# A change to a kernel

A Trainium2 kernel in raw Bass. Each change is traced through the code before it is run; then its result is given, and at the end why.

## The inputs

From the reference program:

~~~python
D_MODEL = 1024
BATCH = 1
SEQ = 256
DEPTH = 1
N_META = 16
EPS = 1e-6
SB_HEADS = 8
SB_HEAD_DIM = D_MODEL // 16
SB_WIDTH = SB_HEADS * SB_HEAD_DIM
SB_BLOCK = 128
GLA_HEADS = 4
GLA_DV = D_MODEL // 8
GLA_DK = GLA_DV // 2
GLA_WIDTH = GLA_HEADS * GLA_DV
GLA_KW = GLA_HEADS * GLA_DK
GLA_GATE_RANK = 16
GLA_TAU = 16.0
GLA_CHUNK = 64
MIX_WIDTH = SB_WIDTH + GLA_WIDTH
IN_SPLITS = [SB_WIDTH, SB_WIDTH, SB_WIDTH, GLA_KW, GLA_KW, GLA_WIDTH, GLA_WIDTH, GLA_GATE_RANK]
IN_COLS = sum(IN_SPLITS)
PEER_HEADS = 8
PEER_NKEYS = 128
PEER_TOPK = 16
PEER_QDIM = 128
PEER_HALF = PEER_QDIM // 2
N_EXPERTS = PEER_NKEYS * PEER_NKEYS
PEER_BLOCK = 256
N_HEADS = 8
HEAD_DIM = 128
ATTN_WIDTH = N_HEADS * HEAD_DIM
N_IDX_HEADS = 8
IDX_DIM = 64
TOPK_MAX = 256
CONV_WIDTH = D_MODEL
CONV_K = 3
D_FF = ((8 * D_MODEL // 3 + 255) // 256) * 256
Q_BLOCK = 128
IDX_SCALE = (N_IDX_HEADS ** -0.5) * (IDX_DIM ** -0.5)
PROJ_WIDTH = int(sum(_PROJ_SIZES))
_drawn_inputs = setup_inputs
def setup_inputs(seed=0):
    out = dict(first_inputs(seed))
    for name, value in second_inputs(seed + 1).items():
        if name != "x":
            out[name + "_2"] = value
    return out
def setup_inputs(seed=0):
    import zlib
    import numpy as np
    out = dict(_drawn_inputs(seed))
    spreads = {}
    factors = {'norm_ffn_g_2': 4.068, 'norm_final_g_2': 2.824}
    for name, (base, spread) in spreads.items():
        noise = np.random.default_rng([zlib.crc32(name.encode()), seed]).standard_normal(out[name].shape)
        drawn = base * np.exp(spread * noise) if base else spread * noise
        out[name] = __import__('jax').numpy.asarray(drawn.astype(out[name].dtype))
    for name, factor in factors.items():
        out[name] = (out[name] * factor).astype(out[name].dtype)
    return out
~~~

## The kernel

This version passes the check below. Parts that the changes do not touch are left out, as marked.

~~~python
import math
from contextlib import ExitStack
import numpy as np
import concourse.bass as bass
from concourse import mybir
F32 = mybir.dt.float32
F32R = mybir.dt.float32r
BF16 = mybir.dt.bfloat16
U32 = mybir.dt.uint32
ALU = mybir.AluOpType
ACT = mybir.ActivationFunctionType
AX = mybir.AxisListType
P = 128
D = 1024
C = D // P
META = 16
REAL = 256
T = META + REAL
# ... lines 19 to 22 left out
SUB = 16
SUBS = REAL // SUB
KEY_BUFS = 4
CLAMP = 40.0
PH, NKEYS, TOPK = 8, 128, 16
SLOTS = PH * TOPK
GROUP = 8
HALF_KEYS = NKEYS // 2
HEADS, HEAD_DIM = 8, 128
IDX_HEADS, IDX_DIM = 8, 64
KEEP = min(256, T // 4)
IDX_SCALE = (IDX_HEADS ** -0.5) * (IDX_DIM ** -0.5)
CONV_K = 3
D_FF = ((8 * D // 3 + 255) // 256) * 256
FF = D_FF // P
NEG = -(2.0 ** 100)
TAKEN = -(2.0 ** 127)
COLS = 128
BLOCK = 1024
RING = 4
# ... lines 43 to 50 stand in the diff
        first[name] = at
        at += n
    return first, dict(counts), at
FIRST, COUNT, BLOCKS = stages()
SMALL = {}
_at = 0
for _name, _n in (("glr", C * GLA_RANK), ("meta_2", C * META), ("gate_up", GLA_HEADS * GLA_DK), ("norm1", C), ("norm2", C),
                  ("norm_f", C), ("norm_mix", C), ("norm_ffn", C), ("norm_final", C), ("sb_norm", 4),
                  ("gla_norm", 4), ("b_gate", 2), ("conv", CONV_K * C)):
    SMALL[_name] = (_at, _n)
    _at += _n
SMALL_COLS = _at
KEYS_COLS = PH * NKEYS
KIWI_COLS = C * (2 * IDX_DIM + IDX_HEADS)
# ... lines 65 to 72 stand in the diff
def build(nc, stream, small_dram, keys_dram, kiwi_dram, x_dram, out_dram):
    with ExitStack() as ctx:
        def sb(name, shape, dt=F32):
            return ctx.enter_context(nc.sbuf_tensor(name, shape, dt))
        def sem(name):
            return ctx.enter_context(nc.semaphore(name))
        ps = ctx.enter_context(nc.psum_tensor("ps", [P, 8, 512], F32))
        work = sb("work", [P, NKEYS * REAL])
# ... lines 81 to 86 left out
        small = sb("small", [P, SMALL_COLS])
# ... lines 88 to 90 left out
        iota = sb("iota", [P, NKEYS])
        onehot1 = sb("onehot1", [P, 2, 3, HALF_KEYS, GROUP], BF16)
        onehot2 = sb("onehot2", [P, 2, NKEYS, GROUP], BF16)
        iota_rows = sb("iota_rows", [P, NKEYS, GROUP], BF16)
# ... lines 95 to 101 left out
        def view(name):
            at, n = SMALL[name]
            return small[:, at:at + n]
# ... lines 105 to 108 left out
        def carve(sizes):
            at, parts = 0, {}
# ... lines 111 to 143 left out
        act_store = work[:, :].rearrange("p (i t) -> p i t", i=NKEYS)
# ... lines 145 to 152 left out
        assert base <= NKEYS * REAL
        qp = route["qp"].rearrange("p (h t) -> p h t", h=PH)
        sc = route["sc"].rearrange("p (c n) -> p c n", c=16)
        two = carve([("feat2", 60 * T), ("v2", 3 * D), ("kidup", T), ("wi", 16), ("score", 2 * T),
                     ("rel", 2 * T), ("selb", 2 * T), ("top8", 16), ("vis", 144), ("lm", 2 * T), ("pr", 2 * T),
                     ("stat", 4 * 16), ("pT", 2 * W), ("ya", C * REAL), ("yc", C * REAL),
                     ("yco", C * REAL)])
        kiwi_w = two["ya"][:, 0:KIWI_COLS].rearrange("p (c n) -> p c n", c=C)
        feat2 = two["feat2"].rearrange("p (n t) -> p n t", n=60)
        v2 = two["v2"].rearrange("p (k n) -> p k n", k=3)
        score = two["score"].rearrange("p (t n) -> p t n", t=2)
        rel = two["rel"].rearrange("p (t n) -> p t n", t=2)
        selb = two["selb"].rearrange("p (t n) -> p t n", t=2)
        lm = two["lm"].rearrange("p (t n) -> p t n", t=2)
        pr = two["pr"].rearrange("p (t n) -> p t n", t=2)
        pT = two["pT"].rearrange("p (t n) -> p t n", t=2)
# ... lines 169 to 175 stand in the diff
        outT = ffa["outT"].rearrange("p (c t) -> p c t", c=C)
        sq_late = work[:, NKEYS * REAL - C * T:]
        landed = [sem(f"landed{i}") for i in range(RING)]
        block_begun, w_hi_ready, w_lo_ready = sem("block_begun"), sem("w_hi_ready"), sem("w_lo_ready")
        x_hi_ready, x_lo_ready = sem("x_hi_ready"), sem("x_lo_ready")
# ... lines 181 to 184 left out
        vec_step, act_step, pool_step = sem("vec_step"), sem("act_step"), sem("pool_step")
# ... lines 186 to 210 left out
        kiwi_ready, kiwi_taken, idx_ready, idx_taken, selected = (
            sem(n) for n in ("kiwi_ready", "kiwi_taken", "idx_ready", "idx_taken", "selected"))
        logits_ready, masked_ready, probs_ready, probs_scaled, probs_turned, turned_taken = (
            sem(n) for n in ("logits_ready", "masked_ready", "probs_ready", "probs_scaled",
                             "probs_turned", "turned_taken"))
        attn_ready, attn_taken, conv_ready, sigmoid_ready, conv_gated, mixed_ready = (
            sem(n) for n in ("attn_ready", "attn_taken", "conv_ready", "sigmoid_ready", "conv_gated",
# ... lines 218 to 220 left out
        X_MIX = (ACTS0 + NKEYS) // 2
        X_CONV, X_ATTN, X_MIXED, X_FFN = X_MIX + 1, X_MIX + 2, X_MIX + 3, X_MIX + 4
        HIDDEN0 = 2 * (X_FFN + 1)
        def split_hi(act, b, turn=None):
# ... lines 225 to 230 left out
            nc.scalar.activation(w_hi[:, k, :], ring[:, k, :], ACT.Copy).then_inc(w_hi_ready, 1)
# ... lines 232 to 238 left out
        def operand_hi(act, n, src, ready, value, each=1, halves=(0, 1)):
            tokens = src.shape[2]
            for half in halves:
                if ready is not None:
                    act.wait_ge(ready, value + each * half)
                c = slice(4 * half, 4 * half + 4)
                nc.scalar.activation(x_parts[tokens][0][:, c, :], src[:, c, :], ACT.Copy).then_inc(x_hi_ready, 1)
        def operand_lo(dve, n, src, halves=(0, 1)):
            tokens = src.shape[2]
            for half in halves:
                dve.wait_ge(x_hi_ready, 2 * n + half + 1)
                c = slice(4 * half, 4 * half + 4)
                nc.vector.tensor_tensor(x_parts[tokens][1][:, c, :], src[:, c, :],
                                        x_parts[tokens][0][:, c, :].bitcast(F32),
                                        ALU.subtract).then_inc(x_lo_ready, 1)
# ... lines 254 to 258 left out
        def tile_is_taken(eng, g):
            eng.wait_ge(tile_taken[g % BANKS], g // BANKS + 1)
        def tiles_are_taken(eng, g):
            for bank in range(BANKS):
                eng.wait_ge(tile_taken[bank], (g - bank + BANKS - 1) // BANKS)
# ... lines 264 to 269 left out
        def _(sp):
# ... lines 271 to 273 left out
            sp.dma_start(small[:, :], small_dram).then_inc(small_landed, 16)
# ... lines 275 to 290 left out
        def _(pool):
# ... lines 292 to 298 left out
            g.iota(iota[:, :], [[1, NKEYS]], base=0, channel_multiplier=0,
# ... lines 300 to 308 left out
            for name, fill, off in (("keep", 0.0, 0), ("hide", NEG, -1)):
                for at, n in ((0, 2 * P), (2 * P, P)):
                    v = one[name][:, at:at + n]
                    g.affine_select(out=v, in_=v, compare_op=ALU.is_ge, fill=fill, base=off,
# ... lines 313 to 321 left out
                                pattern=[[-size, groups], [-1 if name == "bdtri" else 0, inner]],
                                channel_multiplier=1).then_inc(consts, 1)
            pool.wait_ge(y_ready, 1)
            g.memset(two["vis"], 0.0).then_inc(pool_step, 1)
            pool.wait_ge(pool_step, 4)
# ... lines 327 to 334 stand in the diff
            mm = nc.tensor.matmul
            def norm(k, sq, tokens):
                for c in range(C):
                    if c % 2 == 0:
# ... lines 339 to 345 left out
            def column_block(b, g, tokens, turn=0, tile_turn=None, owed=False, operand=None):
                parts_ready(b, turn)
                bank_is_free(pe, g, tile_turn)
                k, (xh, xl), out = b % RING, x_parts[tokens], bank_of(g)[:, 0:tokens]
                for c in range(C):
                    if operand is not None and c % 4 == 0:
                        pe.wait_ge(x_lo_ready, 2 * operand + c // 4 + 1)
                    w = w_hi[:, k, c * P:(c + 1) * P]
                    i = mm(out, w, xh[:, c, :], start=c == 0, stop=False)
                    if c == 0:
                        i.then_inc(block_begun, 1)
                    i = mm(out, w, xl[:, c, :], start=False, stop=False)
                    if c == 0 and owed:
                        i.then_inc(block_begun, 1)
                for c in range(C):
                    last = mm(out, w_lo[:, k, c * P:(c + 1) * P], xh[:, c, :], start=False, stop=c == C - 1)
                last.then_inc(tile_ready, 1)
            def columns(name, tokens, operand, owed=False):
                b0, g0, n = FIRST[name], TILE0[name], COUNT[name]
                looped = n // RING if n > 4 * RING else 0
                if looped:
                    operand_ready(operand)
                    with pe.Fori(0, looped) as i:
                        for k in range(RING):
                            column_block(b0 + k, g0 + k, tokens, i, i)
                for k in range(looped * RING, n):
                    column_block(b0 + k, g0 + k, tokens, owed=owed and k == 0, operand=operand if k == 0 else None)
            def value_blocks(name, between=None):
                xh, xl = x_parts[T]
                for n in range(COUNT[name] // 2):
# ... lines 376 to 378 left out
                    for j in range(3):
                        bank_is_free(pe, g + j)
                        out = bank_of(g + j)[:, 0:2 * COLS].rearrange("p (k n) -> p k n", k=2)
                        at = META + (j - 1) * P if j else 0
# ... lines 383 to 416 left out
            def head_scores(h):
                rows = slice(64 * (h % 2), 64 * (h % 2) + 64)
# ... lines 419 to 425 left out
            def suffix_sums(h):
                pe.wait_ge(sp_ready, h + 1)
                if h < 8:
# ... lines 429 to 436 left out
                    at = P - META - META * h
# ... lines 438 to 478 left out
            for i in range(SUBS):
                for j in range(2):
                    n = 2 * i + j
                    pe.wait_ge(k_decayed, n + 1)
                    for e in range(2):
                        h = 2 * j + e
                        rows = slice(64 * e, 64 * e + 64)
                        q, k = qt[rows, j, SUB * i:SUB * i + SUB], kt[rows, n % KEY_BUFS, :]
                        at = 256 * j + SUB * i
# ... lines 488 to 514 left out
            tiles_are_taken(pe, TILE0["expert_u"])
            for h in range(PH):
                if h >= 2:
                    pe.wait_ge(key_scores_taken, 2 * (h - 1))
                for half in range(2):
                    rows = slice(64 * half, 64 * half + 64)
# ... lines 521 to 524 left out
            b0, g0 = FIRST["expert_u"], TILE0["expert_u"]
# ... lines 526 to 542 left out
            with pe.Fori(16, 32) as i:
                for k in range(RING):
                    column_block(b0 + k, g0 + k, REAL, i, i)
                    if k % 2:
                        gate_tables(i * 2 + (k // 2 - 32), k // 2, 4)
            tiles_are_taken(pe, TILE0["w_in_2_features"])
# ... lines 549 to 568 left out
            b0 = FIRST["expert_v"]
            with pe.Fori(0, 16) as i:
                for k in range(RING):
                    row_block(b0 + k, i, ACTS0 + k)
                    if k % 2:
                        gate_tables(i * 2 + (32 + k // 2), k // 2, 0)
            with pe.Fori(16, 32) as i:
                for k in range(RING):
                    row_block(b0 + k, i, ACTS0 + k)
            close_sums()
            sq = sq_late.rearrange("p (c t) -> p c t", c=C)
# ... lines 580 to 586 stand in the diff
                mm(ps[:, 4, 0:T], kiwi_w[:, c, 0:P], xn[:, c, :], start=c == 0, stop=c == C - 1)
            for t in range(2):
                for c in range(C):
# ... lines 590 to 642 stand in the diff
            columns("w_gate_up_2", REAL, X_FFN)
            open_sums()
            b0, turns = FIRST["w_down_2"], FF // RING
            with pe.Fori(0, turns) as i:
                for k in range(RING):
                    row_block(b0 + k, i, HIDDEN0 + k)
            for k in range(turns * RING, FF):
                row_block(b0 + k, 0, HIDDEN0 + k)
# ... lines 651 to 653 left out
        def _(act):
            a = nc.scalar.activation
            steps = [0]
            def link(ins):
                steps[0] += 1
                ins.then_inc(act_step, 1)
                act.wait_ge(act_step, steps[0])
            def square(src, sq, piece):
                c = slice(2 * piece, 2 * piece + 2)
                a(sq[:, c, :], src[:, c, :], ACT.Square).then_inc(squares_ready, 1)
            def root(k):
                nc.scalar.preload_act_table_set("sqrt_and_others")
# ... lines 666 to 668 left out
            def take(g, out, tokens, turn=0, rows=P):
                act.wait_ge(tile_ready, turn + g + 1)
                a(out, bank_of(g)[0:rows, 0:tokens], ACT.Copy).then_inc(tile_taken[g % BANKS], 1)
            def ahead(b, turn=None):
                split_hi(act, b + LEAD, turn)
            def value_tiles(name, out):
                for n in range(COUNT[name] // 2):
                    ahead(FIRST[name] + 2 * n)
                    ahead(FIRST[name] + 2 * n + 1)
                    for j in range(n % 2, 3, 2):
                        take(TILE0[name] + 3 * n + j, out[:, j, 2 * COLS * n:2 * COLS * (n + 1)], 2 * COLS)
# ... lines 680 to 687 left out
            a(one["glrT"][0:GLA_RANK, :], ps[0:GLA_RANK, 6, 0:T], ACT.Copy).then_inc(glr_taken, 1)
# ... lines 689 to 735 left out
            for n in range(2 * SUBS):
                i, j = n // 2, n % 2
                seen = META + P * (1 + (i >= SUBS // 2))
# ... lines 739 to 741 left out
                a(ke[:, n % KEY_BUFS, 0:seen], nb[:, j, 0:seen], ACT.Exp,
# ... lines 743 to 745 left out
            a(A0[0:META, :, :].rearrange("p (j e) t -> p e j t", e=2),
              ps[0:META, 0:2, :].rearrange("p e (j t) -> p e j t", j=2), ACT.Copy).then_inc(gla_meta_taken, 1)
            act.wait_ge(sb_mixed, 1)
            operand_hi(act, 1, mix, None, 0, halves=(0,))
# ... lines 750 to 752 left out
            operand_hi(act, 1, mix, None, 0, halves=(1,))
            for n in range(8):
                ahead(FIRST["w_out"] + n)
                if n % 2:
                    tile_is_taken(act, TILE0["w_out"] + n - 1)
                    tile_is_taken(act, TILE0["w_out"] + n)
                    square(res[:, :, META:], tokens_of(sq1, REAL), n // 2)
            root(1)
            operand_hi(act, 2, tokens_of(sq1, REAL), normed, 6, 2)
            for h in range(PH):
                ahead(FIRST["w_peer_q"] + h)
                take(TILE0["w_peer_q"] + h, qp[:, h, :], REAL)
            for n in range(2 * PH):
                h, half = n // 2, n % 2
                act.wait_ge(key_scores_ready, n + 1)
                a(sc[:, h:h + 9:8, half * P:half * P + P],
                  ps[:, 4 + 2 * (h % 2) + half, 0:2 * P].rearrange("p (t k) -> p t k", t=2),
                  ACT.Copy).then_inc(key_scores_taken, 1)
            b0, g0 = FIRST["expert_u"], TILE0["expert_u"]
            def experts(first, last):
                with act.Fori(first, last) as i:
                    for k in range(RING):
                        ahead(b0 + k, i)
# ... lines 776 to 784 stand in the diff
            a(slots[:, 3:5, :].rearrange("p j (t n) -> p t j n", t=2),
              ps[:, 4:6, P:3 * P].rearrange("p t (j n) -> p t j n", j=2), ACT.Copy).then_inc(slots_taken, 1)
            experts(16, 32)
            def row_operand(src, b, turn=None):
                ahead(b, turn)
                k = b % RING
                a(x_hi[:, k * REAL:(k + 1) * REAL], src, ACT.Copy).then_inc(x_hi_ready, 1)
            b0 = FIRST["expert_v"]
            for half in range(2):
                act.wait_ge(gates_applied, 32 * (half + 1))
                with act.Fori(16 * half, 16 * half + 16) as i:
                    for k in range(RING):
                        row_operand(act_store[:, i * RING + k, :], b0 + k, i)
# ... lines 798 to 800 left out
            act.dma_start(two["ya"][:, 0:KIWI_COLS], kiwi_dram).then_inc(kiwi_landed, 16)
            for piece in range(4):
                act.wait_ge(residual, piece + 1)
                square(res[:, :, META:], sq_r, piece)
            root(2)
            for piece in range(4):
                act.wait_ge(normed, 4 * 2 + piece + 1)
                square(res, sq, piece)
# ... lines 809 to 830 stand in the diff
                act.wait_ge(masked_ready, n + 1)
                if n >= 2:
                    act.wait_ge(probs_turned, n - 1)
                a(pr[:, n % 2, 0:seen], lm[:, n % 2, 0:seen], ACT.Exp, bias=stat[:, 16 + n:17 + n],
                  accum_out=stat[:, 32 + n:33 + n]).then_inc(probs_ready, 1)
            def turned(n):
                t = n // 8
# ... lines 838 to 860 stand in the diff
            operand_hi(act, X_MIXED, ya, mixed_ready, 1)
            for n in range(8):
                ahead(FIRST["w_out_2"] + n)
                if n % 2:
                    tile_is_taken(act, TILE0["w_out_2"] + n - 1)
                    tile_is_taken(act, TILE0["w_out_2"] + n)
                    square(res[:, :, META:], sq_r, n // 2)
            root(4)
            operand_hi(act, X_FFN, tokens_of(sq_late, REAL), normed, 4 * 4 + 2, 2)
            b0, g0 = FIRST["w_gate_up_2"], TILE0["w_gate_up_2"]
            def gate_tiles(turn=None):
                t = 0 if turn is None else turn
                for k in range(RING):
                    ahead(b0 + k, t)
                    if k < 2:
                        g = g0 + k
# ... lines 877 to 881 left out
            with act.Fori(1, FF // 2) as i:
                gate_tiles(i)
            tiles_are_taken(act, g0 + 2 * FF)
            b0 = FIRST["w_down_2"]
            with act.Fori(0, FF // RING) as i:
                for k in range(RING):
                    row_operand(hidden[:, i * RING + k, :], b0 + k, i)
            for n in range(FF // RING * RING, FF):
                row_operand(hidden[:, n, :], b0 + n)
# ... lines 891 to 895 left out
        def _(dve):
            v = nc.vector
            steps = [0]
            def link(ins):
                steps[0] += 1
                ins.then_inc(vec_step, 1)
                dve.wait_ge(vec_step, steps[0])
            tt, ts, stt = v.tensor_tensor, v.tensor_scalar, v.scalar_tensor_tensor
            def norm(k, src, gain, dst):
                n = T if k in (0, 3) else REAL
                at = SMALL[gain][0]
                dve.wait_ge(sum_ready, k + 1)
                ts(var[:, 0:n], ps[:, norm_bank(k), 0:n], 1.0 / D, EPS, ALU.mult, ALU.add).then_inc(var_ready, 1)
# ... lines 909 to 914 left out
            def take(g, out, tokens, turn=0, rows=P):
                dve.wait_ge(tile_ready, turn + g + 1)
                v.tensor_copy(out, bank_of(g)[0:rows, 0:tokens]).then_inc(tile_taken[g % BANKS], 1)
# ... lines 918 to 920 left out
            def ahead(b, turn=None):
                split_lo(dve, b + LEAD, turn)
            def value_tiles(name, out):
                for n in range(COUNT[name] // 2):
                    ahead(FIRST[name] + 2 * n)
                    ahead(FIRST[name] + 2 * n + 1)
                    for j in range(1 - n % 2, 3, 2):
                        take(TILE0[name] + 3 * n + j, out[:, j, 2 * COLS * n:2 * COLS * (n + 1)], 2 * COLS)
# ... lines 929 to 938 left out
            for j in range(2):
                ts(gx[:, j, :], ps[:, 4 + j, 0:T], small[:, bg + j:bg + j + 1], None, ALU.add).then_inc(gate_biased, 1)
            tiles_are_taken(dve, 16)
            for h in range(8):
                rows = slice(64 * (h % 2), 64 * (h % 2) + 64)
                i = v.tensor_copy(kbd[rows, h // 2, META * h:META * h + META], feat[rows, 4 + h // 2, 0:META])
                link(i) if h < 7 else i.then_inc(kbd_ready, 1)
            def scaled(n):
                if n < 8:
                    dve.wait_ge(z_ready, n + 1)
                    stt(zm[:, n, :], ps[:, 5 + n % 2, 0:W], SB_DIM ** -0.5, one["hide"], ALU.mult,
                        ALU.add).then_inc(z_taken, 1)
                else:
                    dve.wait_ge(z0_ready, 1)
                    ts(zm[:, n, 0:REAL], ps[:, 4, 0:REAL], SB_DIM ** -0.5, None, ALU.mult).then_inc(z0_taken, 1)
            def softplus(n, cols):
# ... lines 955 to 957 left out
                stt(sp_[:, n % 2, 0:cols], zm[:, n, 0:cols], 0.0, soft[:, n % 2, 0:cols], ALU.max,
                    ALU.add).then_inc(sp_ready, 1)
            def log_weight(n, cols):
                dve.wait_ge(s_ready, n + 1)
                bank = 4 if n == 8 else 7
                tt(zm[:, n, 0:cols], zm[:, n, 0:cols], ps[:, bank, 0:cols], ALU.subtract).then_inc(d_ready, 1)
# ... lines 964 to 982 left out
            tt(one["vbd"], ps[:, 6, :], one["bdm"], ALU.mult).then_inc(vbd_ready, 1)
# ... lines 984 to 993 left out
            ts(dq, dq, -CLAMP, CLAMP, ALU.max, ALU.min).then_inc(q_exp_in, 1)
            def head_variance(k, width):
                dve.wait_ge(head_sum, k + 1)
                ts(rh[:, k, :].rearrange("p (b n) -> p b n", b=2), ps[:, 4:6, :], 1.0 / width, EPS, ALU.mult,
                   ALU.add).then_inc(head_var, 1)
            def head_norm(k, gain, bank):
                dve.wait_ge(head_rooted, k + 1)
                link(v.reciprocal(rh[:, k, :], rh[:, k, :]))
                at = SMALL[gain][0]
# ... lines 1003 to 1010 left out
            stt(qt, feat[:, 8:10, META:], GLA_DK ** -0.5, dq, ALU.mult, ALU.mult).then_inc(q_decayed, 1)
            head_variance(0, SB_DIM)
            for n in range(2 * SUBS):
                i, j = n // 2, n % 2
                seen = META + P * (1 + (i >= SUBS // 2))
# ... lines 1016 to 1018 left out
                stt(kt[:, n % KEY_BUFS, 0:seen], ke[:, n % KEY_BUFS, 0:seen], math.exp(CLAMP),
                    feat[:, 10 + j, 0:seen], ALU.min, ALU.mult).then_inc(k_decayed, 1)
            dve.wait_ge(k_used, 2 * SUBS)
            for h in range(GLA_HEADS):
                tt(A[:, h, :], ps[:, 4 + h, 0:W], one["keep"], ALU.mult).then_inc(gla_masked, 1)
# ... lines 1024 to 1028 left out
            tt(mix[:, 4:8, :], mix[:, 4:8, :], sil, ALU.mult).then_inc(gla_mixed, 1)
            operand_lo(dve, 1, mix, halves=(1,))
            def add_tiles(name):
                for n in range(8):
# ... lines 1033 to 1035 left out
                    tt(res[:, n, META:], res[:, n, META:], bank_of(g)[:, 0:REAL], ALU.add).then_inc(
# ... lines 1037 to 1042 left out
            R = route
# ... lines 1044 to 1050 left out
            rows = {k: R[k].rearrange("p (c k) -> p c k", c=16) for k in ("tv", "pos", "ix")}
            cand = R["cand"].rearrange("p (a b) -> p a b", a=TOPK)
            b0 = FIRST["expert_u"]
# ... lines 1054 to 1066 left out
            tt(gate, tv, tv[:, :, 0:1].broadcast_to([P, 16, TOPK]), ALU.subtract).then_inc(tops_shifted, 1)
# ... lines 1068 to 1092 left out
            tt(gate, gate, R["rsum"].unsqueeze(2).broadcast_to([P, 16, TOPK]), ALU.mult).then_inc(routed, 1)
            def onehots(n, k, tokens, half):
# ... lines 1095 to 1098 left out
                tt(matched, first, spread(3, HALF_KEYS), ALU.is_equal).then_inc(keys_matched, 1)
# ... lines 1100 to 1104 left out
            def apply_gates(n, k, tokens, half, bank0):
# ... lines 1106 to 1108 left out
                tt(h, h, g, ALU.mult).then_inc(gates_applied, 1)
            def row_operand(src, n, b, turn=None):
# ... lines 1111 to 1113 left out
                tt(x_lo[:, part], src, x_hi[:, part].bitcast(F32), ALU.subtract).then_inc(x_lo_ready, 1)
# ... lines 1115 to 1120 left out
            link(tt(gate_f, gate_rest, slots[:, 1, :], ALU.subtract))
            link(v.tensor_copy(slots[:, 2, :], gate_f))
            bv = FIRST["expert_v"]
            for half in range(2):
                n0, bank0 = 32 * half, 4 - 4 * half
                tiles_are_taken(dve, TILE0["expert_u"] + HALF_KEYS * (half + 1))
                def turn_of_four(turn):
                    t = 0 if turn is None else turn
                    for k in range(RING):
                        if half:
                            row_operand(act_store[:, t * RING + k, :], ACTS0 + k, bv + k, t)
                        else:
                            ahead(b0 + HALF_KEYS + k, t)
                        at = t * (2 * GROUP) + GROUP * (k // 2)
                        if k % 2 == 0:
                            onehots(t * 2 + (n0 + k // 2), k // 2, bass.ds(at, GROUP), half)
                        elif turn is not None or k > 1:
                            apply_gates(t * 2 + (n0 + k // 2 - 1), 1 - k // 2, bass.ds(at - GROUP, GROUP), half, bank0)
                turn_of_four(None)
                with dve.Fori(1, 16) as i:
                    turn_of_four(i)
                apply_gates(n0 + 31, 1, slice(REAL - GROUP, REAL), half, bank0)
            with dve.Fori(16, 32) as i:
                for k in range(RING):
                    row_operand(act_store[:, i * RING + k, :], ACTS0 + k, bv + k, i)
            def add_sums(n):
                dve.wait_ge(y_ready, n)
                for m in range(4):
                    r = res[:, 2 * m:2 * m + 2, META:]
                    tt(r, r, ps[:, 4 + m, :].rearrange("p (c t) -> p c t", c=2), ALU.add).then_inc(residual, 1)
            add_sums(1)
            link(v.tensor_copy(res[:, :, 0:META], meta_2))
            dve.wait_ge(residual, 4)
            norm(2, res[:, :, META:], "norm_f", res[:, :, META:])
# ... lines 1155 to 1173 stand in the diff
                       ALU.mult).then_inc(idx_taken, 1)
                    dve.wait_ge(idx_taken, n + 1)
                    if h:
# ... lines 1177 to 1200 stand in the diff
                    link(v.match_replace(out=s, in_to_replace=top8[:, 0:8], in_values=s, imm_value=TAKEN))
# ... lines 1202 to 1207 stand in the diff
                seen = META + P * (t + 1)
                dve.wait_ge(logits_ready, n + 1)
# ... lines 1210 to 1216 stand in the diff
                seen = META + P * (n // 8 + 1)
                dve.wait_ge(probs_ready, n + 1)
                link(v.reciprocal(stat[:, 48 + n:49 + n], stat[:, 32 + n:33 + n]))
                m = pr[:, n % 2, 0:seen]
# ... lines 1221 to 1232 stand in the diff
                dve.wait_ge(tile_ready, g + 1)
                tt(yc[:, n, :], bank_of(g)[:, 0:REAL], feat2[:, GA + n, META:], ALU.mult).then_inc(
                    tile_taken[g % BANKS], 1)
            tiles_are_taken(dve, TILE0["w_out_2"])
            for half in range(2):
                c = slice(4 * half, 4 * half + 4)
                tt(ya[:, c, :], yc[:, c, :], yco[:, c, :], ALU.add).then_inc(mixed_ready, 1)
            operand_lo(dve, X_MIXED, ya)
            add_tiles("w_out_2")
            norm(4, res[:, :, META:], "norm_ffn", tokens_of(sq_late, REAL))
            operand_lo(dve, X_FFN, tokens_of(sq_late, REAL))
            b0, g0 = FIRST["w_gate_up_2"], TILE0["w_gate_up_2"]
            with dve.Fori(0, FF // 2) as i:
                for k in range(RING):
                    ahead(b0 + k, i)
                    if k > 1:
                        g = g0 + k
                        dve.wait_ge(tile_taken[(g - 2) % BANKS], i + ((g - 2) // BANKS + 1))
                        dve.wait_ge(tile_ready, i * RING + (g + 1))
                        tt(hidden[:, i * 2 + (k - 2), :], bank_of(g)[:, 0:REAL], sg[:, k - 2, :],
                           ALU.mult).then_inc(tile_taken[g % BANKS], 1)
            b0 = FIRST["w_down_2"]
            with dve.Fori(0, FF // RING) as i:
                for k in range(RING):
                    row_operand(hidden[:, i * RING + k, :], HIDDEN0 + k, b0 + k, i)
            for n in range(FF // RING * RING, FF):
                row_operand(hidden[:, n, :], HIDDEN0 + n, b0 + n)
# ... lines 1260 to 1262 left out
def columns_to_blocks(w):
    n = w.shape[1]
    return w.reshape(C, P, n // COLS, COLS).transpose(2, 1, 0, 3).reshape(n // COLS, P, BLOCK)
def rows_to_blocks(w):
    return w.reshape(-1, P, BLOCK)
def kernel(**inputs):
# ... lines 1269 to 1271 left out
    w1, w2 = a["w_in"][0], a["w_in_2"][0]
    o1 = np.cumsum([0, 512, 512, 512, 256, 256, 512, 512, 16])
    o2 = np.cumsum([0, 1024, 1024, 1024, 512, 64, 8, 1024, 1024, 1024, 1024, 1024])
    def cut(w, o, *ids):
        return np.concatenate([w[:, o[i]:o[i + 1]] for i in ids], axis=1)
    gate = a["w_gate_2"][0].reshape(D, FF // 2, 1, 2 * COLS)
    up = a["w_up_2"][0].reshape(D, FF // 2, 1, 2 * COLS)
    gate_up = np.concatenate([gate, up], axis=2).reshape(D, 2 * D_FF)
    stream = np.concatenate([
        columns_to_blocks(cut(w1, o1, 0, 1, 3, 4, 6)),
        columns_to_blocks(cut(w1, o1, 2, 5)),
        columns_to_blocks(a["w_out"][0]),
# ... lines 1284 to 1291 stand in the diff
        columns_to_blocks(gate_up),
        rows_to_blocks(a["w_down_2"][0]),
    ], axis=0)
    assert stream.shape == (BLOCKS, P, BLOCK)
    def features(w):
        return w.reshape(C, P, -1).transpose(1, 0, 2).reshape(P, -1)
    ki, wi = cut(w2, o2, 4), cut(w2, o2, 5)
    keys = np.concatenate([a["sub_keys1"][0].transpose(2, 0, 1), a["sub_keys2"][0].transpose(2, 0, 1)])
    parts = {
        "glr": features(cut(w1, o1, 7)), "meta_2": features(a["meta_tokens_2"].T),
# ... lines 1302 to 1307 left out
        "conv": a["conv_w_2"][0].reshape(CONV_K * C, P).T,
    }
    small = np.concatenate([parts[k].reshape(P, n) for k, (_, n) in SMALL.items()], axis=1)
    tokens = np.concatenate([a["meta_tokens"], a["x"][0]])
    arrays = {"stream": stream, "small": np.ascontiguousarray(small),
# ... lines 1313 to 1319 left out
    build(nc, dram["stream"], dram["small"], dram["keys"], dram["kiwi"], dram["tokens"], out)
# ... lines 1321 to 1323 left out
~~~

## The check

Each version is built for the chip and then run in the instruction-level simulator with its race detector on. The run must end, and the outputs must be finite and agree with the reference within bounds. A version can fail by a data race, a semaphore race, a deadlock, NaN or inf, wrong values, a read of memory that it has not written, or a refusal by the build. The simulator fills memory that was never written with NaN and refuses most reads of bytes that still belong to an earlier tile. The race detector takes semaphore waits and drains, with what follows from them, as order. Queue order serves between TensorE's matmuls and transposes, except in the row-tile case below; on another engine it does not order a compute instruction's write after an earlier compute instruction's read, whatever the distance. It also counts as data races, when nothing orders them, two engines on one PSUM bank and 32-partition quadrant, reads included; two matmuls from different row tiles of one tiling mode into one bank and quadrant; and two Pool instructions in which different Q7 cores both read or both write the same 16 partitions, the cores being counted from each operand's start partition. A wait on an engine's compute instruction covers its earlier compute instructions. Most reads of SBUF or PSUM bytes last written under another tensor's name are refused, padding included.

## Change 1, to the kernel above

~~~diff
--- before.py
+++ after.py
@@ -43,8 +43,8 @@
 LEAD = 2
 def stages():
     counts = [("w_in_features", 16), ("w_in_values", 8), ("w_out", 8), ("w_peer_q", 8),
-              ("expert_u", NKEYS), ("expert_v", NKEYS), ("w_in_2_features", 60),
-              ("w_in_2_values", 8), ("w_conv_out_2", 8), ("w_attn_out_2", 8), ("w_out_2", 8),
+              ("expert_u", NKEYS), ("expert_v", NKEYS), ("w_in_2_features", 44),
+              ("w_in_2_values", 8), ("w_in_2_gates", 16), ("w_conv_out_2", 8), ("w_attn_out_2", 8), ("w_out_2", 8),
               ("w_gate_up_2", 2 * D_FF // COLS), ("w_down_2", D_FF // COLS)]
     first, at = {}, 0
     for name, n in counts:
@@ -65,8 +65,8 @@
 TILE0 = {}
 _at = 0
 for _name, _n in (("w_in_features", 16), ("w_in_values", 12), ("w_out", 8), ("w_peer_q", 8),
-                  ("expert_u", NKEYS), ("w_in_2_features", 60), ("w_in_2_values", 12),
-                  ("w_conv_out_2", 8), ("w_attn_out_2", 8), ("w_out_2", 8), ("w_gate_up_2", 2 * FF)):
+                  ("expert_u", NKEYS), ("w_in_2_features", 44), ("w_in_2_values", 12),
+                  ("w_in_2_gates", 16), ("w_conv_out_2", 8), ("w_attn_out_2", 8), ("w_out_2", 8), ("w_gate_up_2", 2 * FF)):
     TILE0[_name] = _at
     _at += _n
 BANKS = 4
@@ -169,7 +169,7 @@
         ya = two["ya"].rearrange("p (c t) -> p c t", c=C)
         yc = two["yc"].rearrange("p (c t) -> p c t", c=C)
         yco = two["yco"].rearrange("p (c t) -> p c t", c=C)
-        KF, CU, CC, QF, CB, GA, GB, QI = range(0, 64, 8)
+        QI, CU, CC, CB, KF, QF, GA, GB = 0, *range(4, 60, 8)
         ffa = carve([("ffa", FF * REAL), ("sg", 2 * REAL), ("outT", C * REAL)])
         hidden = ffa["ffa"].rearrange("p (n t) -> p n t", n=FF)
         sg = ffa["sg"].rearrange("p (n t) -> p n t", n=2)
@@ -327,8 +327,10 @@
             g.affine_select(out=two["vis"], in_=two["vis"], compare_op=ALU.is_ge, fill=NEG, base=META,
                             pattern=[[-1, META + P]], channel_multiplier=1).then_inc(vis_ready, 1)
             pool.wait_ge(sigmoid_ready, 1)
-            tiles_are_taken(pool, TILE0["w_conv_out_2"] + 8)
-            g.tensor_tensor(yco, yco, feat2[:, GB:GB + 8, META:], ALU.mult).then_inc(conv_gated, 1)
+            for n in range(C):
+                tile_is_taken(pool, TILE0["w_conv_out_2"] + n)
+                g.tensor_tensor(yco[:, n, :], yco[:, n, :], feat2[:, GB + n, META:],
+                                ALU.mult).then_inc(conv_gated, 1)
         CONSTS = 12
         @block.tensor
         def _(pe):
@@ -580,7 +582,9 @@
             sq_r = sq_late[:, 0:C * REAL].rearrange("p (c t) -> p c t", c=C)
             norm(2, sq_r, REAL)
             norm(3, sq, T)
-            columns("w_in_2_features", T, X_MIX)
+            b0, g0 = FIRST["w_in_2_features"], TILE0["w_in_2_features"]
+            for n in range(4):
+                column_block(b0 + n, g0 + n, T, operand=X_MIX if n == 0 else None)
             xn = tokens_of(sq_late, T)
             pe.wait_ge(kiwi_landed, 16)
             for c in range(C):
@@ -590,53 +594,73 @@
                     last = mm(ps[:, 5, 8 * t:8 * t + 8], xn[:, c, META + P * t:META + P * t + P],
                               kiwi_w[:, c, P:P + IDX_HEADS], start=c == 0, stop=c == C - 1)
             last.then_inc(kiwi_ready, 1)
+            for n in range(16):
+                t, h = n // 8, n % 8
+                if n % 2 == 0:
+                    column_block(b0 + 4 + n // 2, g0 + 4 + n // 2, T)
+                if n == 0:
+                    tiles_are_taken(pe, g0 + 4)
+                    pe.wait_ge(kiwi_taken, 2)
+                elif n > 1:
+                    pe.wait_ge(idx_taken, n - 1)
+                seen = META + P * (t + 1)
+                rows = slice(64 * (h % 2), 64 * (h % 2) + 64)
+                mm(ps[:, 4 + n % 2, 0:seen], feat2[rows, QI + h // 2, META + P * t:META + P * t + P],
+                   two["kidup"][rows, 0:seen], start=True, stop=True).then_inc(idx_ready, 1)
+            with pe.Fori(3, 11) as i:
+                for k in range(RING):
+                    column_block(b0 + k, g0 + k, T, i, i)
             value_blocks("w_in_2_values")
-            pe.wait_ge(kiwi_taken, 2)
-            tiles_are_taken(pe, TILE0["w_in_2_values"])
-            for t in range(2):
-                seen = META + P * (t + 1)
-                for h in range(IDX_HEADS):
-                    n = 8 * t + h
-                    rows = slice(64 * (h % 2), 64 * (h % 2) + 64)
-                    if n >= 2:
-                        pe.wait_ge(idx_taken, n - 1)
-                    mm(ps[:, 4 + n % 2, 0:seen], feat2[rows, QI + h // 2, META + P * t:META + P * t + P],
-                       two["kidup"][rows, 0:seen], start=True, stop=True).then_inc(idx_ready, 1)
-            columns("w_conv_out_2", REAL, X_CONV, owed=True)
-            tiles_are_taken(pe, TILE0["w_attn_out_2"])
-            pe.wait_ge(idx_taken, 16)
             def attention_scores(n):
                 t, h = n // 8, n % 8
                 seen = META + P * (t + 1)
-                if n >= 2:
-                    pe.wait_ge(masked_ready, n - 1)
-                mm(ps[:, n % 2, 0:seen], feat2[:, QF + h, META + P * t:META + P * t + P],
+                if n:
+                    pe.wait_ge(masked_ready, n)
+                mm(ps[:, 4, 0:seen], feat2[:, QF + h, META + P * t:META + P * t + P],
                    feat2[:, KF + h, 0:seen], start=True, stop=True).then_inc(logits_ready, 1)
-            def attention_values(n):
-                t, h = n // 8, n % 8
+            def attention_turn(n):
+                t = n // 8
                 pe.wait_ge(probs_scaled, n + 1)
-                if n >= 2:
-                    pe.wait_ge(turned_taken, n - 1)
-                turned = ps[:, 2 + n % 2, :]
+                if n:
+                    pe.wait_ge(turned_taken, n)
+                turned = ps[:, 5, :]
                 p = pr[:, n % 2, :]
                 last = nc.tensor.transpose(turned[0:META, 0:P], p[:, 0:META], ident[:, :])
                 for c in range(t + 1):
                     last = nc.tensor.transpose(turned[:, P * (c + 1):P * (c + 2)],
                                                p[:, META + P * c:META + P * (c + 1)], ident[:, :])
                 last.then_inc(probs_turned, 1)
+            def attention_values(n):
+                t, h = n // 8, n % 8
                 pe.wait_ge(turned_taken, n + 1)
-                o = ps[:, 4 + 2 * t + h // 4, P * (h % 4):P * (h % 4) + P]
+                if n >= 8 and n % 4 == 0:
+                    pe.wait_ge(attn_taken, n // 4 - 1)
+                o = ps[:, 6 + n // 4 % 2, P * (h % 4):P * (h % 4) + P]
                 cols = slice(P * h, P * h + P)
                 mm(o, v2[0:META, 0, cols], pT[0:META, n % 2, 0:P], start=True, stop=False)
                 for c in range(t + 1):
                     last = mm(o, v2[:, 1 + c, cols], pT[:, n % 2, P * (c + 1):P * (c + 2)], start=False,
                               stop=c == t)
                 last.then_inc(attn_ready, 1)
+            b0, g0 = FIRST["w_in_2_gates"], TILE0["w_in_2_gates"]
+            pe.wait_ge(idx_taken, 16)
             attention_scores(0)
-            for n in range(16):
+            for n in range(18):
+                if n < 16:
+                    column_block(b0 + n, g0 + n, T, owed=n == 0)
+                else:
+                    column_block(FIRST["w_conv_out_2"] + n - 16, TILE0["w_conv_out_2"] + n - 16, REAL,
+                                 operand=X_CONV if n == 16 else None)
+                if n == 0:
+                    tiles_are_taken(pe, g0)
+                if n >= 2:
+                    attention_values(n - 2)
+                if 1 <= n < 17:
+                    attention_turn(n - 1)
                 if n < 15:
                     attention_scores(n + 1)
-                attention_values(n)
+            for n in range(2, 8):
+                column_block(FIRST["w_conv_out_2"] + n, TILE0["w_conv_out_2"] + n, REAL)
             columns("w_attn_out_2", REAL, X_ATTN)
             columns("w_out_2", REAL, X_MIXED)
             norm(4, sq_r, REAL)
@@ -776,9 +800,11 @@
                         act.wait_ge(tile_ready, i * RING + (g0 + k + 1))
                         a(act_store[:, i * RING + k, :], bank_of(g0 + k)[:, 0:REAL],
                           ACT.Gelu).then_inc(tile_taken[(g0 + k) % BANKS], 1)
+            nc.scalar.preload_act_table_set("gelu_and_others")
             experts(0, 13)
             act.wait_ge(tops_shifted, 1)
             a(route["gate"], route["gate"], ACT.Exp).then_inc(tops_exp, 1)
+            nc.scalar.preload_act_table_set("gelu_and_others")
             experts(13, 16)
             act.wait_ge(slots_ready, 1)
             a(gate_f.rearrange("p (t n) -> p t n", t=2), ps[:, 4:6, 0:P], ACT.Copy).then_inc(slots_taken, 1)
@@ -809,22 +835,22 @@
             root(3)
             operand_hi(act, X_MIX, sq, normed, 4 * 3 + 2, 2)
             b0, g0 = FIRST["w_in_2_features"], TILE0["w_in_2_features"]
-            with act.Fori(0, 15) as i:
-                for k in range(RING):
-                    ahead(b0 + k, i)
-                    if k % 2 == 0:
-                        take(g0 + k, feat2[:, i * RING + k, :], T, i * RING)
+            for n in range(4):
+                ahead(b0 + n)
+                take(g0 + n, feat2[:, n, :], T)
+            ahead(b0 + 4)
             act.wait_ge(kiwi_ready, 1)
             a(two["kidup"], ps[:, 4, 0:T], ACT.Copy).then_inc(kiwi_taken, 1)
             a(two["wi"], ps[:, 5, 0:16], ACT.Copy, scale=IDX_SCALE).then_inc(kiwi_taken, 1)
+            for n in range(4, 12):
+                if n > 4:
+                    ahead(b0 + n)
+                take(g0 + n, feat2[:, n, :], T)
+            with act.Fori(3, 11) as i:
+                for k in range(RING):
+                    ahead(b0 + k, i)
+                    take(g0 + k, feat2[:, i * RING + k, :], T, i * RING)
             value_tiles("w_in_2_values", v2)
-            tiles_are_taken(act, TILE0["w_in_2_values"])
-            a(feat2[:, GA:GA + 16, :], feat2[:, GA:GA + 16, :], ACT.Sigmoid).then_inc(sigmoid_ready, 1)
-            act.wait_ge(conv_ready, 1)
-            operand_hi(act, X_CONV, yc, None, 0)
-            for n in range(8):
-                ahead(FIRST["w_conv_out_2"] + n)
-                take(TILE0["w_conv_out_2"] + n, yco[:, n, :], REAL)
             stat = two["stat"]
             def probs(n):
                 seen = META + P * (n // 8 + 1)
@@ -838,23 +864,37 @@
                 act.wait_ge(probs_turned, n + 1)
                 if n >= 2:
                     act.wait_ge(attn_ready, n - 1)
-                link(a(pT[0:META, n % 2, 0:P], ps[0:META, 2 + n % 2, 0:P], ACT.Copy))
+                link(a(pT[0:META, n % 2, 0:P], ps[0:META, 5, 0:P], ACT.Copy))
                 end = P * (t + 2)
-                a(pT[:, n % 2, P:end], ps[:, 2 + n % 2, P:end], ACT.Copy).then_inc(turned_taken, 1)
+                a(pT[:, n % 2, P:end], ps[:, 5, P:end], ACT.Copy).then_inc(turned_taken, 1)
             def outputs(n):
                 t, q = n // 2, n % 2
                 act.wait_ge(attn_ready, 4 * (n + 1))
                 a(ya[:, 4 * q:4 * q + 4, P * t:P * t + P],
-                  ps[:, 4 + n, :].rearrange("p (h m) -> p h m", h=4), ACT.Copy).then_inc(attn_taken, 1)
-            probs(0)
-            for n in range(16):
-                if n < 15:
-                    probs(n + 1)
-                turned(n)
-                if n % 4 == 0 and n:
-                    outputs(n // 4 - 1)
-            outputs(3)
-            act.wait_ge(attn_taken, 4)
+                  ps[:, 6 + n % 2, :].rearrange("p (h m) -> p h m", h=4), ACT.Copy).then_inc(attn_taken, 1)
+            for n in range(18):
+                if n < 16:
+                    ahead(FIRST["w_in_2_gates"] + n)
+                else:
+                    ahead(FIRST["w_conv_out_2"] + n - 16)
+                if n < 16:
+                    probs(n)
+                    take(TILE0["w_in_2_gates"] + n, feat2[:, GA + n, :], T)
+                if n == 15:
+                    act.wait_ge(conv_ready, 1)
+                    operand_hi(act, X_CONV, yc, None, 0)
+                if n > 15:
+                    take(TILE0["w_conv_out_2"] + n - 16, yco[:, n - 16, :], REAL)
+                if 1 <= n < 17:
+                    turned(n - 1)
+                if n >= 2 and (n - 2) % 4 == 3:
+                    outputs((n - 2) // 4)
+            for n in range(2, 8):
+                ahead(FIRST["w_conv_out_2"] + n)
+                take(TILE0["w_conv_out_2"] + n, yco[:, n, :], REAL)
+                if n == 2:
+                    a(feat2[:, GA:GA + 16, :], feat2[:, GA:GA + 16, :], ACT.Sigmoid).then_inc(sigmoid_ready, 1)
+            tiles_are_taken(act, TILE0["w_attn_out_2"])
             operand_hi(act, X_ATTN, ya, None, 0)
             for n in range(8):
                 ahead(FIRST["w_attn_out_2"] + n)
@@ -1155,19 +1195,16 @@
             norm(3, res, "norm_mix", tokens_of(sq_late, T))
             operand_lo(dve, X_MIX, tokens_of(sq_late, T))
             b0, g0 = FIRST["w_in_2_features"], TILE0["w_in_2_features"]
-            with dve.Fori(0, 15) as i:
-                for k in range(RING):
-                    ahead(b0 + k, i)
-                    if k % 2:
-                        take(g0 + k, feat2[:, i * RING + k, :], T, i * RING)
-            value_tiles("w_in_2_values", v2)
-            tiles_are_taken(dve, TILE0["w_in_2_values"])
+            for n in range(5):
+                ahead(b0 + n)
             dve.wait_ge(kiwi_taken, 2)
             dve.wait_ge(vis_ready, 1)
             for t in range(2):
                 seen = META + P * (t + 1)
                 for h in range(IDX_HEADS):
                     n = 8 * t + h
+                    if n % 2 == 0 and n:
+                        ahead(b0 + 4 + n // 2)
                     dve.wait_ge(idx_ready, n + 1)
                     out = score[:, t, 0:seen] if h == 0 else rel[:, n % 2, 0:seen]
                     ts(out, ps[:, 4 + n % 2, 0:seen], 0.0, two["wi"][:, n:n + 1], ALU.max,
@@ -1177,24 +1214,14 @@
                         link(tt(score[:, t, 0:seen], score[:, t, 0:seen], out, ALU.add))
                 part = score[:, t, P * t:seen]
                 link(tt(part, part, two["vis"], ALU.add))
-            u = feat2[:, CU:CU + 8, :]
-            link(tt(u, u, feat2[:, CC:CC + 8, :], ALU.mult))
-            at = SMALL["conv"][0]
-            for c in range(C):
-                w = [small[:, at + C * k + c:at + C * k + c + 1] for k in range(CONV_K)]
-                link(ts(yc[:, c, :], u[:, c, META:], w[2], None, ALU.mult))
-                for k in (1, 0):
-                    off = META - (CONV_K - 1) + k
-                    link(stt(yc[:, c, :], u[:, c, off:off + REAL], w[k], yc[:, c, :], ALU.mult, ALU.add))
-            tt(yc, yc, feat2[:, CB:CB + 8, META:], ALU.mult).then_inc(conv_ready, 1)
-            operand_lo(dve, X_CONV, yc)
-            for n in range(8):
-                ahead(FIRST["w_conv_out_2"] + n)
             top8 = two["top8"]
+            b = b0 + 12
             for t in range(2):
                 seen = META + P * (t + 1)
                 s = score[:, t, 0:seen]
                 for r in range(-(-KEEP // 8)):
+                    ahead(b)
+                    b += 1
                     link(v.max(top8[:, 0:8], s))
                     if 8 * (r + 1) > KEEP:
                         link(v.memset(top8[:, KEEP - 8 * r:8], TAKEN))
@@ -1202,6 +1229,24 @@
                 link(ts(selb[:, t, 0:seen], s, TAKEN, NEG, ALU.not_equal, ALU.mult))
                 part = selb[:, t, P * t:seen]
                 link(tt(part, part, two["vis"], ALU.add))
+            at = SMALL["conv"][0]
+            u = feat2[:, CU:CU + 8, :]
+            for c in range(C):
+                ahead(b)
+                b += 1
+                if c == 0:
+                    tiles_are_taken(dve, g0 + CB + 8)
+                w = [small[:, at + C * k + c:at + C * k + c + 1] for k in range(CONV_K)]
+                link(tt(u[:, c, :], u[:, c, :], feat2[:, CC + c, :], ALU.mult))
+                link(ts(yc[:, c, :], u[:, c, META:], w[2], None, ALU.mult))
+                for k in (1, 0):
+                    off = META - (CONV_K - 1) + k
+                    link(stt(yc[:, c, :], u[:, c, off:off + REAL], w[k], yc[:, c, :], ALU.mult, ALU.add))
+                i = tt(yc[:, c, :], yc[:, c, :], feat2[:, CB + c, META:], ALU.mult)
+                link(i) if c < C - 1 else i.then_inc(conv_ready, 1)
+            for n in range(b, b0 + COUNT["w_in_2_features"]):
+                ahead(n)
+            value_tiles("w_in_2_values", v2)
             stat = two["stat"]
             def mask_logits(n):
                 t = n // 8
@@ -1210,7 +1255,7 @@
                 if n >= 2:
                     dve.wait_ge(probs_ready, n - 1)
                 m = lm[:, n % 2, 0:seen]
-                link(stt(m, ps[:, n % 2, 0:seen], HEAD_DIM ** -0.5, selb[:, t, 0:seen], ALU.mult, ALU.add))
+                link(stt(m, ps[:, 4, 0:seen], HEAD_DIM ** -0.5, selb[:, t, 0:seen], ALU.mult, ALU.add))
                 link(v.tensor_reduce(stat[:, n:n + 1], m, AX.X, ALU.max))
                 ts(stat[:, 16 + n:17 + n], stat[:, n:n + 1], -1.0, None, ALU.mult).then_inc(masked_ready, 1)
             def scale_probs(n):
@@ -1221,12 +1266,16 @@
                 ts(m, m, stat[:, 48 + n:49 + n], None, ALU.mult).then_inc(probs_scaled, 1)
             mask_logits(0)
             for n in range(16):
+                ahead(FIRST["w_in_2_gates"] + n)
+                scale_probs(n)
                 if n < 15:
                     mask_logits(n + 1)
-                scale_probs(n)
+            operand_lo(dve, X_CONV, yc)
+            for n in range(8):
+                ahead(FIRST["w_conv_out_2"] + n)
             operand_lo(dve, X_ATTN, ya)
             dve.wait_ge(sigmoid_ready, 1)
-            dve.wait_ge(conv_gated, 1)
+            dve.wait_ge(conv_gated, C)
             for n in range(8):
                 ahead(FIRST["w_attn_out_2"] + n)
                 g = TILE0["w_attn_out_2"] + n
@@ -1284,8 +1333,9 @@
         columns_to_blocks(a["w_peer_q"][0]),
         columns_to_blocks(a["expert_u"][0].T),
         rows_to_blocks(a["expert_v"][0]),
-        columns_to_blocks(cut(w2, o2, 1, 6, 8, 0, 7, 9, 10, 3)),
+        columns_to_blocks(cut(w2, o2, 3, 6, 8, 7, 1, 0)),
         columns_to_blocks(cut(w2, o2, 2)),
+        columns_to_blocks(cut(w2, o2, 9, 10)),
         columns_to_blocks(a["w_conv_out_2"][0]),
         columns_to_blocks(a["w_attn_out_2"][0]),
         columns_to_blocks(a["w_out_2"][0]),
~~~

### Trace

1. The diff, in its order.
 - Stages: features 60 to 44, new `w_in_2_gates` 16 (stream blocks). TILE0 takes the same split.
 - Feature indices QI..GB are renumbered in `feat2`.
 - Pool: `yco` gating becomes eight instructions on `conv_gated`.
 - PE: kiwi after 4 blocks (banks 4, 5). Index products are interleaved with blocks 4..11, then a Fori for 12..43. Attention uses banks 4, 5, 6, 7, interleaved with gate blocks and two conv blocks in banks 0-3.
 - ACT: two gelu preloads. ACT takes all feature and gate tiles, with a new attention order and a later sigmoid.
 - DVE: `ahead` calls are spread over index, top-k and conv work. The conv runs per channel, `scale_probs` precedes `mask_logits`, and `operand_lo(X_CONV)` is later.
 - Host: `cut` order.

2. Do layout and indices agree? `0, *range(4, 60, 8)` gives QI=0, CU=4, CC=12, CB=20, KF=28, QF=36, GA=44, GB=52, eight names for eight values. `cut(w2, o2, 3, 6, 8, 7, 1, 0)` has widths 4+8·5=44 blocks, matching the ids formerly tied to QI, CU, CC, CB, KF, QF. `cut(..., 9, 10)` gives GA, GB. FIRST: features 296, values 340, gates 348, conv 364 (before: 296+60+8=364). TILE0: 172, 216, 228, 244 (before: 244). All these are multiples of 4, so slots and banks keep their phase.

3. Is every block split exactly once? On DVE: 0..4, then 5..11 (`if n % 2 == 0 and n`, n=2..14). KEEP=68 gives 9 rounds, twice, so 12..29. The conv gives 30..37 and the closing range 38..43. On ACT: 0..3, 4, 5..11, then Fori(3,11) for 12..43. PE: 0..3, 4+n//2 = 4..11, Fori(3,11) for 12..43. All three agree.

4. Kiwi and index phase. The bodies of `split_hi` and `parts_ready` are left out. Since `ahead(b)` prepares b+2 in a four-slot ring, it must need block b-2 finished, that is block b-1 begun. DVE `ahead(4)` needs block 3 begun, which precedes kiwi. PE block 4+m (n=2m) needs `ahead(2+m)`: for m=2 it is in the first five, for m=3 `ahead(5)` at DVE n=2, for m=7 `ahead(9)` at n=10. DVE n=14 needs block 10 begun, at PE n=12. No cycle. ACT does not depend on the index products.

5. Can the first index product meet unfinished data? It waits `tiles_are_taken(pe, g0 + 4)`, covering QI tiles 0..3, and `kiwi_taken` 2, covering `kidup`, `wi` and banks 4 and 5. For n=2, `idx_taken` ≥1 frees bank 4; for n=15, ≥14 frees bank 5. Even heads use rows 0-63 in bank 4, odd heads rows 64-127 in bank 5, so no bank gets two row tiles of that mode.

6. Conv on DVE. At c=0 `tiles_are_taken(dve, g0 + CB + 8)` waits for tiles 0..27. The last DVE call before it is `ahead(b0+30)`, so PE has parts beyond 27 and ACT takes them without needing DVE. Channel c reads CU 4..11, CC 12..19, CB 20..27. Each step is linked, so the scaled `u[:, c, :]` is complete before the taps, and c=7 increments `conv_ready`. DVE later reads `yc` in `operand_lo` only after `x_hi_ready`, which follows ACT's `conv_ready` wait. Ordered.

7. `attention_scores(0)` stands before `tiles_are_taken(pe, g0)`. Are Q and K written? Value tiles 216..227 go through `bank_is_free`; tile 219 requires tile 215 (feature 43) taken, and 216..218 likewise cover 212..214. All features come from ACT in order. Bank 4 is clear by `idx_taken` 16. V tiles are covered by the later wait at n=0, before `attention_values(0)` at n=2.

8. `owed`. The gates' first block follows the value blocks and increments twice, the role w_conv_out_2 had. `ahead(gates 1)` needs that extra increment. PE reaches it after score 0, which needs nothing from the gate `ahead` calls. Gates 0 and 1 come from the value stage's last two `ahead` calls.

9. Attention slots.
 - Bank 4: score n waits `masked_ready` n; that increment follows the linked read of score n-1.
 - Bank 5: turn n waits `turned_taken` n, the second copy, with the first linked.
 - Banks 6/7: groups 0,1,2,3 use 6,7,6,7. n=8 waits `attn_taken` 1, n=12 waits 2.
 - `pT` slot: `turned(n)` waits `attn_ready` n-1.
 - `pr` slot: `probs(n)` waits `probs_turned` n-1.
 - `lm` slot: `mask_logits(n)` waits `probs_ready` n-1.
 - Accumulation: each `start=True` clears the whole bank's bits on the quadrants it writes, per the Trainium skill's PSUM page, but the earlier columns' sums are closed and their data stays.

10. Cycle hunt in the 18-turn loop.
 - n=0: DVE `mask(0)` takes score 0. PE block 0 and score 1 need `masked_ready` 1. ACT `probs(0)` and take follow. DVE `scale(0)`, then `mask(1)` on score 1.
 - n=1: PE turn 0 needs `scale(0)`; score 2 needs `mask(1)`, made in DVE turn 0. ACT `probs(1)`, take, `turned(0)`.
 - n=8: PE values 6 need `turned(6)` from ACT turn 7; turn 7 needs `scale(7)` from DVE turn 7; score 9 needs `mask(8)`, DVE turn 7. ACT turn 7 needs PE turn 7 only. Every edge goes back a turn or to an earlier point of the same one.
 - n=10: values 8 need `outputs(0)`, done by ACT at n=5.
 - n=15: ACT takes gate tile 15, waits `conv_ready`, then splits X_CONV.
 - n=16: PE conv 0 needs `x_lo_ready`, which DVE gives after `scale_probs(15)`, itself needing score 15 from PE n=14. Turn 15 follows.
 - n=17: values 15 need `turned(15)`, ACT n=16; `outputs(3)` wait for them. No cycle.

11. Does the X_CONV split overwrite operands still in use? It follows `take` of gate 15, whose `tile_ready` comes on the last matmul; the tensor engine page says matmuls complete in program order. The gates' `x_parts[T]` reads are over.

12. The sigmoid has lost its `tiles_are_taken(act, ...)`. Is ACT's read of gate tiles ordered after its own copies? `take` of conv 2 proves through bank waits only gates 0..14. Gate 15 (tile 243, bank 3) stays open by that route. A second route: ACT's X_CONV conversions stand after that take; `x_hi_ready` is awaited by DVE, `x_lo_ready` by PE conv 0, and its `tile_ready` by ACT. A wait on an engine's compute instruction covers its earlier compute instructions, so gate 15 is covered too.

13. `act.wait_ge(attn_taken, 4)` is gone before ACT reads `ya`. `tiles_are_taken(act, TILE0["w_attn_out_2"])` awaits ACT's own conv takes 4..7, later than `outputs(3)`, so it covers them. It also ends PE's use of the X_CONV operand. `ya` first held kiwi weights, whose reads ended at `kiwi_ready`.

14. Pool. Each instruction waits `tile_taken` for its own tile; Pool waits for the sigmoid first. All operands are SBUF, start at partition 0, so the cores match. DVE waits `conv_gated` C=8. DVE's later `yc` overwrite follows attn_out `tile_ready`, after every X_CONV read.

15. Preloads. `gelu_and_others` is a real set name per the ScalarE page and holds gelu. Exp follows the first and the second comes after it. The Skill's note that a function missing from the active set gives garbage is met by a load placed before such an activation; `root` already preloads and is followed by other functions. Whether the simulator refuses this is not shown by any printed line.

16. Weighing. No fault followed. The riskiest new access is the sigmoid's read of gate 15, closed by `operand_hi(act, X_CONV, yc, None, 0)` standing after that take, with PE's `x_lo_ready` wait. Remaining risk is in the unseen split and wait bodies. The forecast is a pass.

Verdict before the run: it passes the check (chance of passing: 87 in 100).

### Result

The version passed the check.

## Why change 1 passed

A near version failed with a data race:

~~~text
PsumBankConflict: PSUM bank conflict (core 0): DVE READ(ps) and the earlier PE WRITE(ps) both use PSUM bank 0, partitions 0-31, and nothing orders them: the earlier instruction is PE instruction #10463 and engine DVE is only synchronized with PE instructions through #10460.
Prior Instruction I-3202 :  PE Matmult out=[dt.float32@ps_set:[[4096, 128], [1, 272]]] in=[dt.float32r@x_hi_set+272:[[2176, 128], [1, 272]], dt.float32r@w_hi_set+128:[[4096, 128], [1, 128]]] start_tensor_calc=False stop_tensor_calc=False tile_size=(128, 128) tile_position=(0, 0) 
[cut]
~~~

From that version to this one:

~~~diff
--- before.py
+++ after.py
@@ -602,6 +602,6 @@
                     tiles_are_taken(pe, g0 + 4)
                     pe.wait_ge(kiwi_taken, 2)
-                else:
-                    pe.wait_ge(idx_taken, n - 1) if n > 1 else None
+                elif n > 1:
+                    pe.wait_ge(idx_taken, n - 1)
                 seen = META + P * (t + 1)
                 rows = slice(64 * (h % 2), 64 * (h % 2) + 64)
@@ -1256,5 +1256,5 @@
                     dve.wait_ge(probs_ready, n - 1)
                 m = lm[:, n % 2, 0:seen]
-                link(stt(m, ps[:, n % 2, 0:seen], HEAD_DIM ** -0.5, selb[:, t, 0:seen], ALU.mult, ALU.add))
+                link(stt(m, ps[:, 4, 0:seen], HEAD_DIM ** -0.5, selb[:, t, 0:seen], ALU.mult, ALU.add))
                 link(v.tensor_reduce(stat[:, n:n + 1], m, AX.X, ALU.max))
                 ts(stat[:, 16 + n:17 + n], stat[:, n:n + 1], -1.0, None, ALU.mult).then_inc(masked_ready, 1)
~~~

The place where this could most easily break is the new bank split. Gate blocks now run in banks 0 to 3 while attention is in progress, so the scores had to leave those banks. PE writes them with `mm(ps[:, 4, 0:seen], ...)`, and DVE must read the same place: `link(stt(m, ps[:, 4, 0:seen], ...))`.

The near version kept `ps[:, n % 2, 0:seen]` in that read. Its message names a DVE read of bank 0 against a PE matmul 272 columns wide, with `w_hi_set+128` and `x_hi_set+272`. That fits the c=1 high product of gate block 0 (block 348, slot 0; tile 228, bank 0). DVE is synchronized through #10460, likely `attention_scores(0)`; #10463 would then be the third matmul of `column_block`. The read is that `stt`, since it is the only difference with an effect; that it is the call `mask_logits(0)` is likely, since the message names no source line. The other differing edit, `elif n > 1`, issues the same waits.

The deciding rule comes from the check and the message: two engines on one PSUM bank and quadrant need an order. The Trainium skill's PSUM page gives the same rule for the chip.

In bank 4, `pe.wait_ge(masked_ready, n)` holds each new score behind the linked DVE read of the previous one, and `idx_taken` 16 clears the bank first.

The trace in hindsight. The forecast was right. Step 9 decided it: score n waits `masked_ready` n, after the read of score n-1, though it never quoted the DVE operand `ps[:, 4, 0:seen]` that the near version got wrong.

Step 4 is false in "ACT does not depend on the index products": ACT takes feature tile 6 only after PE block 6, which queues behind `pe.wait_ge(idx_taken, n - 1)` with value 2 at n=3.

Step 10 is false in "ACT turn 7 needs PE turn 7 only": `probs(7)` also waits `masked_ready` 8, from DVE turn 6. It is also false that PE block 0 needs `masked_ready` 1: `column_block` for n=0 stands before that wait, which only score 1 makes. None of these makes a cycle.

Steps 4, 7, 8 and 12 rested on left-out code: the split waits, the value blocks or `bank_is_free`; the pass settles those orders for the simulator, and step 15's doubt about the preloads.

To carry over. When a change moves an intermediate to another PSUM bank so that other matmuls can use the old one, check that the writer and every reader name the new bank, and that a wait holds the next write behind the last read.
